# A change to a kernel

A Trainium2 kernel in raw Bass. Each change is traced through the code before it is run; then its result is given, and at the end why.

## The inputs

From the reference program:

~~~python
D_MODEL = 1024
BATCH = 1
SEQ = 512
DEPTH = 1
CHUNK = 64
Q_BLOCK = 128
FOX_HEADS = 8
FOX_HEAD_DIM = 64
FOX_WIDTH = FOX_HEADS * FOX_HEAD_DIM
DIFF_HEADS = 4
DIFF_HALF_DIM = 64
DIFF_HEAD_DIM = 2 * DIFF_HALF_DIM
DIFF_WIDTH = DIFF_HEADS * DIFF_HEAD_DIM
MIX_WIDTH = FOX_WIDTH + DIFF_WIDTH
IN_COLS = 3 * FOX_WIDTH + FOX_HEADS + 3 * DIFF_WIDTH
PEER_HEADS = 8
PEER_N_KEYS = 128
PEER_N_EXPERTS = PEER_N_KEYS * PEER_N_KEYS
PEER_HALF_DIM = 128
PEER_QUERY_DIM = 2 * PEER_HALF_DIM
PEER_TOPK = 16
PEER_TOKEN_BLOCK = 128
RMS_EPS = 1e-6
kernel_name = "hybrid_fox_diffattn_peer_block"
_drawn_inputs = setup_inputs
def setup_inputs(seed: int = 0) -> dict:
    key = jax.random.key(seed)
    ks = jax.random.split(key, 17)
    f32 = jnp.float32
    n = lambda k, shape, sc: jax.random.normal(k, shape, f32) * sc
    return {
        "x": n(ks[0], (BATCH, SEQ, D_MODEL), 1.0),
        "norm1_g": 1.0 + n(ks[1], (DEPTH, D_MODEL), 0.02),
        "w_in": n(ks[2], (DEPTH, D_MODEL, IN_COLS), D_MODEL ** -0.5),
        "b_f": 2.5 + n(ks[3], (DEPTH, FOX_HEADS), 0.5),
        "lambda_q1": n(ks[4], (DEPTH, DIFF_HALF_DIM), 0.1),
        "lambda_k1": n(ks[5], (DEPTH, DIFF_HALF_DIM), 0.1),
        "lambda_q2": n(ks[6], (DEPTH, DIFF_HALF_DIM), 0.1),
        "lambda_k2": n(ks[7], (DEPTH, DIFF_HALF_DIM), 0.1),
        "subln_g": 1.0 + n(ks[8], (DEPTH, DIFF_HEAD_DIM), 0.02),
        "w_out": n(ks[9], (DEPTH, MIX_WIDTH, D_MODEL), MIX_WIDTH ** -0.5),
        "norm2_g": 1.0 + n(ks[10], (DEPTH, D_MODEL), 0.02),
        "peer_w_q": n(ks[11], (DEPTH, D_MODEL, PEER_HEADS * PEER_QUERY_DIM), D_MODEL ** -0.5),
        "peer_sub_keys": n(ks[12], (DEPTH, PEER_HEADS, 2, PEER_N_KEYS, PEER_HALF_DIM), PEER_HALF_DIM ** -0.5),
        "peer_u": n(ks[13], (DEPTH, PEER_N_EXPERTS, D_MODEL), D_MODEL ** -0.5),
        "peer_v": n(ks[14], (DEPTH, PEER_N_EXPERTS, D_MODEL), 0.5),
        "final_g": 1.0 + n(ks[15], (D_MODEL,), 0.02),
    }
def setup_inputs(seed=0):
    import zlib
    import numpy as np
    out = dict(_drawn_inputs(seed))
    spreads = {}
    factors = {}
    for name, (base, spread) in spreads.items():
        noise = np.random.default_rng([zlib.crc32(name.encode()), seed]).standard_normal(out[name].shape)
        drawn = base * np.exp(spread * noise) if base else spread * noise
        out[name] = __import__('jax').numpy.asarray(drawn.astype(out[name].dtype))
    for name, factor in factors.items():
        out[name] = (out[name] * factor).astype(out[name].dtype)
    return out
~~~

## The kernel

This version passes the check below. Parts that the changes do not touch are left out, as marked.

~~~python
import math
from contextlib import ExitStack
import concourse.bass as bass
from concourse import mybir
F32 = mybir.dt.float32
I32 = mybir.dt.int32
U32 = mybir.dt.uint32
ALU = mybir.AluOpType
ACT = mybir.ActivationFunctionType
AX = mybir.AxisListType.X
P = 128
HALF_BANK = 256
# ... lines 13 to 17 left out
GROUPS = [[0], [1, 2, 3]]
SEQ_TILES = 4
HOST_HEADS = 7
# ... lines 21 to 24 left out
TURN_LAG, VALUES_LAG = 3, 4
JOINS = 3
COLS = 4
# ... lines 28 to 30 left out
EARLY_PLACES = 6
EARLY_SLABS = 18
FORE_PLACES = 4
WARM_UPS = 12
# ... lines 35 to 40 stand in the diff
        return a.reshape(-1, P, a.shape[1]).transpose(1, 0, 2).reshape(P, -1)
    starts = [base + c for base in (0, FOX, 2 * FOX, 3 * FOX + heads, 4 * FOX + heads, 5 * FOX + heads)
              for c in range(0, FOX, HALF_BANK)]
    d = w_out.shape[0]
# ... lines 45 to 48 left out
def build(nc, x, x_cols, gain_cols, first_halves, slabs, f_cols, b_f, lambda_q1, lambda_k1, lambda_q2, lambda_k2, subln_g,
          norm2_g, sub_cols, peer_u, peer_v, peer_uv, final_g, out):
    _, SEQ, D = x.shape
    KC = D // P
    FH = b_f.shape[1]
    HD = lambda_q1.shape[1]
    DH = subln_g.shape[1]
    NDH = D // 2 // DH
    FW = FH * HD
    TILES = SEQ // P
    K1 = P
    PH = sub_cols.shape[1] // (2 * P)
    TOPK = 16
# ... lines 62 to 67 left out
    for kind, base in (("qa", 0), ("ka", FW), ("va", 2 * FW),
                       ("qb", 3 * FW + FH), ("kb", 4 * FW + FH), ("vb", 5 * FW + FH)):
        for c in range(0, FW, SLAB):
            in_kinds.append((kind, base + c, c))
    N_IN, N_OUT = len(in_kinds), (D // BANK) ** 2
# ... lines 73 to 85 left out
    def at_step(g, half, step):
        run = run_of(g, half)
        return run[step] if 0 <= step < len(run) else None
# ... lines 89 to 93 left out
    map_no = {tm: i for i, tm in enumerate(map_list)}
# ... lines 95 to 103 left out
        ps = []
# ... lines 105 to 110 left out
    def share(p):
        kind, tiles = p[0], len(GROUPS[p[1]]) if len(p) > 1 and p[0] != "attend" else 1
        if kind == "attend":
            _, g, half, step = p
            each = (len(items_of(half)) + VALUES_LAG) / (2 * len(items_of(half)))
# ... lines 116 to 125 left out
    def woven(a, b):
        def placed(ps):
            total, at, out = sum(share(p) for p in ps), 0.0, []
            for p in ps:
                at += share(p)
                out.append((at / total, p))
            return out
        return [p for _, p in sorted(placed(a) + placed(b), key=lambda x: x[0])]
    def pieces_of(g):
        tiles, last = GROUPS[g], GROUPS[g][-1]
        ps = [("norm1", g, tiles[0])] if g == 0 else []
# ... lines 137 to 143 left out
        fox, dif = [], []
# ... lines 145 to 149 left out
            fox += [("selq", g, t + 1) for t in tiles[:-1] if s == FH * tiles.index(t) + 2]
            fox += [("mixT", g, t, 0) for t in tiles[:-1] if s == over(t, 0) + 2]
        for s in range(steps_of(g, 1)):
            dif += [("attend", g, 1, s)]
            dif += [("mix", g, t) for t in tiles if s == over(t, 1)]
            dif += [("mixT", g, last, 0)] if s == 2 else []
            dif += [("mixT", g, t, 1) for t in tiles[:-1] if s == over(t, 1) + 3]
        first_out = [("outproj", g, s, t) for s in range(N_OUT // 2) for t in tiles]
        if g == 0:
            ps += woven(fox, keyed) + [("turn", g, VALUE_SLABS[0] - 1), ("lamrow",)]
# ... lines 160 to 166 stand in the diff
                    ps += [("mixT", g, t, 1)]
                ps += [("outproj", g, s, t)]
                if g == 0 and s == N_OUT // 2:
                    ps += [("factors", g)]
                if s == N_OUT - 1 and t == tiles[0]:
                    ps += [("norm2", g, t)]
        ps += [("hT", g, tiles[0])]
        for t in tiles[1:]:
# ... lines 175 to 184 left out
    GRP = TOPK // COLS
    SLOTS = HOST_HEADS * GRP
    GAPS = 2 * COLS + 1
# ... lines 188 to 191 left out
    total, at = sum(share(p) for p in later), 0.0
# ... lines 193 to 203 left out
        for step, p in ((0, ("query", g_late, 2 * hd)), (2, ("query", g_late, 2 * hd + 1)), (4, ("keys", g_late, hd))):
# ... lines 205 to 216 left out
        elif kind in ("forget", "lamrow", "query"):
# ... lines 218 to 246 left out
    with ExitStack() as ctx:
        def sb(name, shape, dt=F32):
            return ctx.enter_context(nc.sbuf_tensor(name, shape, dt))
        def sem(name):
            return ctx.enter_context(nc.semaphore(name))
# ... lines 252 to 261 left out
        qT = store[:, q_at:k_at].rearrange("p (c n) -> p c n", c=KC)
        kv_t = store[:, k_at:k_at + KC * SEQ].rearrange("p (c n) -> p c n", c=KC)
# ... lines 264 to 267 left out
        hn = sb("hn", [P, D])
# ... lines 269 to 275 left out
        mix = mix_mem[:, 0:D]
# ... lines 277 to 293 left out
        selq = mix_mem[:, D:D + FH * P].rearrange("p (a b n) -> p a b n", a=FH // 2, b=2)
        caug = sb("caug", [P, SEQ])
# ... lines 296 to 307 left out
        stat1 = sb("stat1", [P, 3 * later])
        factor_diag = fin[:, 0:later * P]
        factor_rows = fin[:, later * P:2 * later * P]
        ones_block = fin[:, D - P:D]
# ... lines 312 to 318 stand in the diff
        cand = sb("cand", [P, TOPK, TOPK])
        top_v = sb("top_v", [P, TOPK])
        top_p = sb("top_p", [P, TOPK], U32)
        top_hl = sb("top_hl", [P, 2, TOPK], U32)
        onehot = sb("onehot", [P, 2 * TOPK, TOPK])
        cand_w = onehot[:, 0:TOPK, :]
# ... lines 325 to 334 stand in the diff
        slab_mem = [m[:, k * KC * SLAB:(k + 1) * KC * SLAB]
                    for m in (w_ring[:, :, :, :].rearrange("p s c n -> p (s c n)"),
                              v_ring[:, :, :].rearrange("p a b -> p (a b)"),
                              u_ring[:, :, :].rearrange("p a b -> p (a b)")) for k in range(2)]
        assert len(slab_mem) == EARLY_PLACES
        slab_mem += [map_mem[:, k * KC * SLAB:(k + 1) * KC * SLAB] for k in range(2)]
# ... lines 341 to 348 left out
        EARLY_ROWS = len(row_mem) - 4
        row_mem += [store[:, 0:PH * 2 * K1], mix_mem[:, :]]
        RING = len(row_mem)
        row_mem += [m for flat in (w_flat, act_mem) for m in halves_of(flat)]
        FULL_RING = len(row_mem)
        FULL_FROM = LATE_EVERY * LATE_HEADS * COLS + FULL_RING
        place_rows, places = {}, []
        for i in range((HEADS - HOST_HEADS) * TOPK):
            if i < FULL_FROM:
                place = i % RING
            elif i < FULL_FROM + FULL_RING - RING:
                place = RING + i - FULL_FROM
            else:
                place = places[i - FULL_RING]
# ... lines 363 to 368 left out
        sc_b = [bank("sc0"), bank("sc1"), acc[1]]
# ... lines 370 to 387 left out
        pool_const = sem("pool_const")
# ... lines 389 to 397 left out
        selq_ready = sem("selq_ready")
        sc_full, sc_drained = sem("sc_full"), sem("sc_drained")
# ... lines 400 to 402 left out
        squares_in = sem("squares_in")
        c_ready = sem("c_ready")
        tr_full, tr_drained = sem("tr_full"), sem("tr_drained")
        pv_done = sem("pv_done")
# ... lines 407 to 412 stand in the diff
        dot_done = sem("dot_done")
        gelu_done = sem("gelu_done")
        coef_done = sem("coef_done")
        diag_done = sem("diag_done")
# ... lines 417 to 445 left out
        def slab_view(n, sl):
# ... lines 447 to 449 left out
            return w.rearrange("p (c n) -> p c n", c=KC)
        HOSTED = HOST_HEADS * TOPK
        def row_place(n, c):
            i = TOPK * n + c - HOSTED
            return places[i], place_rows[places[i]].index(i) + 1
        def u_row(n, c):
            return row_mem[row_place(n, c)[0]][:, 0:D]
        def v_row(n, c):
# ... lines 458 to 469 stand in the diff
        @block.sync
        def _(sp):
            sp.dma_start(gain_c[:, :], gain_cols).then_inc(g1_in, 16)
            sp.dma_start(xs[:, :], x_cols[0]).then_inc(xt_in, 16)
            def load_slab(n):
                g, sl = slab_order[n]
                place, before = slab_place(n)
# ... lines 477 to 480 left out
                sp.dma_start(slab_mem[place], slabs[sl]).then_inc(slab_in[place], 16)
# ... lines 482 to 499 left out
            sp.dma_start(g2b[:, :], norm2_g.broadcast_to([P, D])).then_inc(gains_in, 16)
# ... lines 501 to 505 left out
            sp.dma_start(gfb[:, :], final_g.rearrange("(a n) -> a n", a=1).broadcast_to([P, D])).then_inc(out_done, 16)
# ... lines 507 to 516 left out
            sp.wait_ge(last_scaled, 1)
            sp.dma_start(out[0, SEQ - P:SEQ, 0:BANK], fin[:, 0:BANK]).then_inc(out_done, 16)
            sp.wait_ge(out_done, 16 * (TILES + 2))
        @block.gpsimd
        def _(pool):
# ... lines 522 to 529 stand in the diff
                                    base=0, pattern=[[-1, P]], channel_multiplier=1).then_inc(pool_const, 1)
            def gather_u(n, c):
                if n or c >= U_RING:
                    pool.wait_ge(dot_done, TOPK * n + c + 1 - U_RING)
# ... lines 534 to 536 left out
            def gather_v(n, c):
                if n or c >= V_RING:
                    pool.wait_ge(v_used, TOPK * n + c + 1 - V_RING)
                nc.gpsimd.indirect_dma_start(
                    out=v_ring[:, c % V_RING, :], out_offset=None, in_=peer_v[0],
                    in_offset=bass.IndirectOffsetOnAxis(ap=eidx[n % 3][:, c:c + 1], axis=0)).then_inc(v_in[c % V_RING], 16)
            def gather_row(n, c):
                place, lap = row_place(n, c)
                if lap > 1:
                    pool.wait_ge(v_used, HOSTED + place_rows[place][lap - 2] + 1)
                elif place == 0:
                    pool.wait_ge(pv_done, len(item_list))
# ... lines 549 to 554 stand in the diff
                nc.gpsimd.indirect_dma_start(
                    out=row_mem[place], out_offset=None, in_=peer_uv,
                    in_offset=bass.IndirectOffsetOnAxis(ap=eidx[n % 3][:, c:c + 1], axis=0)).then_inc(row_in[place], 16)
            def numbers_of(n):
                pool.wait_ge(topk_step, TK * n + TK_IDX)
            numbers_of(0)
            for c in range(COLS):
# ... lines 562 to 564 left out
            for n in range(HOST_HEADS):
                for c in range(TOPK):
                    ahead = TOPK * n + c + COLS
                    if ahead < HOSTED:
# ... lines 569 to 578 stand in the diff
            def mm_bank(name):
                n = mm_no[name]
                if n >= len(mm):
                    pe.wait_ge(*emptied(MM[n - len(mm)]))
# ... lines 583 to 626 left out
            def piece(kind, *p):
# ... lines 628 to 685 left out
                elif kind == "query":
# ... lines 687 to 691 left out
                    pe.wait_ge(*emptied(("hT", GROUPS[g][-1], 1)))
# ... lines 693 to 713 left out
            def attend(g, half, step):
                if step == 0 and (g, half) == (0, 1):
                    pe.wait_ge(*emptied(("turn", 0, VALUE_SLABS[0] - 1)))
                elif step == 0:
                    pe.wait_ge(*emptied(("project", g, N_IN // 2 * (half + 1) - 1, len(GROUPS[g]) - 1)))
                if half == 0:
                    scores(g, half, step)
                    turned_map(g, half, step)
                else:
                    turned_map(g, half, step)
                    scores(g, half, step)
                values(g, half, step)
            def scores(g, half, step):
                if at_step(g, half, step):
                    t, it = at_step(g, half, step)
                    nk, j = P * (t + 1), GROUPS[g].index(t)
                    if it == 0:
                        pe.wait_ge(selq_ready, 2 * (t + 1))
                    for m in maps_of(it):
                        k = map_no[(t, m)]
                        if k >= len(sc_b):
                            pe.wait_ge(sc_drained, k + 1 - len(sc_b))
                        bk = sc_b[k % len(sc_b)]
                        if m < FH:
                            lo, ch = HD * (m % 2), m // 2
                        else:
                            lo, ch = HD * ((m - FH) % 2), KC // 2 + (m - FH) // 2
                        mo = nc.tensor.matmul(bk[:, 0:nk], qT[lo:lo + HD, ch, j * P:(j + 1) * P], kv_t[lo:lo + HD, ch, 0:nk],
                                              start=True, stop=(m >= FH))
                        if m < FH:
                            mo = nc.tensor.matmul(bk[:, 0:nk], selq[lo:lo + 40, m // 2, t % 2, :], caug[lo:lo + 40, 0:nk], start=False, stop=True)
                        mo.then_inc(sc_full, 1)
            def turned_map(g, half, step):
                if at_step(g, half, step - TURN_LAG):
                    t, it = at_step(g, half, step - TURN_LAG)
                    k = item_no[(t, it)]
                    if it < FH:
                        pe.wait_ge(exp_done, map_no[(t, it)] + 1)
                    else:
                        pe.wait_ge(comb_done, 2 * (NDH * t + it - FH + 1))
# ... lines 754 to 767 left out
            def values(g, half, step):
                if at_step(g, half, step - VALUES_LAG):
                    t, it = at_step(g, half, step - VALUES_LAG)
# ... lines 771 to 774 left out
                    if g == 0 and it >= FH:
                        pe.wait_ge(*emptied(("project", 0, VALUE_SLABS[(it - FH) * DH // SLAB], 0)))
# ... lines 777 to 783 left out
            def peer_group(n, g0):
                for c in range(g0, g0 + COLS):
                    first = (n == HOST_HEADS or n % PH == 0) and c == 0
                    if first and n == HOST_HEADS:
                        pe.wait_ge(*emptied(MM[MM_HOSTED - 1]))
                        pe.wait_ge(*emptied(next(u for u in reversed(MM) if u[0] not in ON_SCALAR)))
                        pe.wait_ge(sc_drained, len(map_list))
                    elif first:
                        pe.wait_ge(acc_drained, 2 * (n // PH))
                    if first and n // PH == TILES - 1:
                        first = False
# ... lines 795 to 797 left out
                    place, lap = row_place(n, c)
                    pe.wait_ge(row_in[place], 16 * lap)
                    pe.wait_ge(diag_done, TOPK * n + c + 1 - HOSTED)
                    for half in range(2):
                        last = nc.tensor.matmul(acc[half][:, :], diag[:, c % COLS, :], v_row(n, c)[:, half * BANK:(half + 1) * BANK],
                                                start=first, stop=(n % PH == PH - 1 and c == TOPK - 1))
                    last.then_inc(v_used, 1)
# ... lines 805 to 811 stand in the diff
                for grp in range(GRP):
                    for gap in range(GAPS):
                        for p_ in pieces_in(n, grp, gap):
                            piece(*p_)
            for n in range(HOST_HEADS, HEADS):
                for grp in range(GRP):
                    peer_group(n, grp * COLS)
# ... lines 819 to 822 left out
        def _(act):
# ... lines 824 to 830 left out
            def root(dst, src, scale, count=None):
# ... lines 832 to 834 left out
                nc.scalar.activation(dst, src, ACT.Sqrt, scale=scale, bias=eps[:, 0:1]).then_inc(act_norm, 1)
            def norm_rows(kind, t, st):
                nc.scalar.activation(xs[:, :] if t else hn[:, :], h[:, t, :], ACT.Square,
                                     accum_out=stat[:, st:st + 1]).then_inc(squared, 1)
                act.wait_ge(squared, squares[(kind, t)])
                nc.scalar.activation(stat[:, st + 1:st + 2], stat[:, st:st + 1], ACT.Sqrt, scale=1.0 / D,
                                     bias=eps[:, 0:1]).then_inc(act_norm, 1)
# ... lines 842 to 844 left out
            def piece(kind, *p):
# ... lines 846 to 850 left out
                elif kind == "mix":
                    act.wait_ge(pv_done, item_no[(p[1], ITEMS - 1)] + 1)
                    for a in range(NDH):
                        last = nc.scalar.activation(xs[:, a * DH:(a + 1) * DH], o_b[:, a * DH:(a + 1) * DH], ACT.Square,
                                                    accum_out=stat[:, 8 + a:9 + a])
# ... lines 856 to 963 left out
                elif kind == "selq" and p[0]:
                    g, t = p
                    act.wait_ge(c_ready, 2 * (g + 1))
                    if t > 1:
                        act.wait_ge(sc_full, map_no[(t - 2, FH - 1)] + 1)
                    for odd in range(2):
                        own = HD * odd + 32
                        for a in range(FH // 2):
                            last = nc.scalar.activation(selq[own:own + FH, a, t % 2, :], c_all[:, t * P:(t + 1) * P], ACT.Copy,
                                                        scale=ident[0:FH, 2 * a + odd:2 * a + odd + 1])
                        last.then_inc(selq_ready, 1)
                elif kind == "attend":
                    g, half, step = p
                    if at_step(g, half, step - TURN_LAG):
                        t, it = at_step(g, half, step - TURN_LAG)
                        k, nk = item_no[(t, it)], P * (t + 1)
# ... lines 980 to 982 left out
                        nc.scalar.activation(pT[:, k % 2, 0:nk], tr_b[:, 0:nk], ACT.Copy).then_inc(tr_drained, 1)
                    if at_step(g, half, step):
                        t, it = at_step(g, half, step)
                        for m in maps_of(it):
                            k = map_no[(t, m)]
                            act.wait_ge(sc_drained, k + 1)
                            s = s_maps[:, k % S_RING, 0:P * (t + 1)]
                            nc.scalar.activation(s, s, ACT.Exp, scale=-1.0, bias=negmax[t % 2][:, m:m + 1],
                                                 accum_out=rowsum[t % 2][:, m:m + 1]).then_inc(exp_done, 1)
                        if half == 1:
# ... lines 993 to 996 left out
                            act.wait_ge(exp_done, map_no[(t, m2)] + 1)
                            if k >= JOINS:
                                act.wait_ge(tr_full, item_no[((k - JOINS) // NDH, FH + (k - JOINS) % NDH)] + 1)
                            nc.scalar.activation(first_diag[:, k % JOINS, :], ident[:, :], ACT.Copy,
                                                 scale=sums[:, m2:m2 + 1]).then_inc(comb_done, 1)
# ... lines 1002 to 1009 stand in the diff
            def peer_group(n, par, g0):
                gelu(n, par, g0)
                act.wait_ge(coef_done, GRP * n + g0 // COLS + 1)
                for c in range(COLS):
                    act.wait_ge(v_used, TOPK * n + g0 + c + 1 - COLS)
                    nc.scalar.activation(diag[:, c, :], ident[:, :], ACT.Copy,
                                         scale=coef[:, par, g0 + c:g0 + c + 1]).then_inc(diag_done, 1)
            def peer_last(n, par, g0):
                for c in range(g0, g0 + COLS):
                    act.wait_ge(dot_done, TOPK * n + c + 1)
                    nc.scalar.activation(gel[:, par, c:c + 1], hid[:, par, c:c + 1], ACT.Gelu).then_inc(gelu_done, 1)
                    act.wait_ge(coef_done, by_row(n, c))
                    act.wait_ge(v_used, TOPK * n + c + 1 - COLS)
                    nc.scalar.activation(diag[:, c - g0, :], ident[:, :], ACT.Copy,
                                         scale=coef[:, par, c:c + 1]).then_inc(diag_done, 1)
            def fin_last(t):
                nc.scalar.activation(stat[:, 7:8], eps[:, :], ACT.Sqrt)
                act.wait_ge(v_used, PH * TOPK * TILES)
                for half in range(2):
                    if half:
                        act.wait_ge(last_made, 1)
                    nc.scalar.activation(xs[:, half * BANK:(half + 1) * BANK], acc[half][:, :], ACT.Square,
                                         accum_out=stat[:, 8 + half:9 + half]).then_inc(last_squared, 1)
                act.wait_ge(fin_step, FIN * t + 1)
                nc.scalar.activation(stat[:, 7:8], stat[:, 10:11], ACT.Sqrt, scale=1.0 / D, bias=eps[:, 0:1]).then_inc(fin_root, 1)
                act.wait_ge(fin_step, FIN * t + 2)
                nc.scalar.activation(fin[:, 0:BANK], fin[:, 0:BANK], ACT.Copy, scale=fin_inv[:, 0:1]).then_inc(last_scaled, 1)
            def fin_rt(t):
                act.wait_ge(fin_step, FIN * t + 1)
# ... lines 1039 to 1057 stand in the diff
                    if n == HEADS - 1 and grp >= GRP - 2:
                        peer_last(n, n % 2, grp * COLS)
                        continue
                    peer_group(n, n % 2, grp * COLS)
                    if n % PH == 0 and grp == 0:
                        fin_rt(n // PH - 1)
                    if grp == 2 and n + 1 < HEADS:
# ... lines 1065 to 1070 left out
        def _(dve):
# ... lines 1072 to 1192 left out
            def attend(g, half, step):
# ... lines 1194 to 1206 left out
                if half == 0 and at_step(g, half, step - VALUES_LAG):
                    t, it = at_step(g, half, step - VALUES_LAG)
# ... lines 1209 to 1217 left out
            def after_topk(n, k):
                dve.wait_ge(topk_step, TK * n + k)
            def topk_first(n, par):
                dve.wait_ge(*emptied(("keys", n % PH, n // PH)))
                def after(k):
                    after_topk(n, k)
                s1 = [key_sc[:, n, 0:K1], key_sc[:, n, K1:2 * K1]]
                for q in range(2):
                    nc.vector.max(tk_v[:, q, 0:8], s1[q]).then_inc(topk_step, 1)
                for q in range(2):
                    after(q + 1)
                    nc.vector.match_replace(tk_w[:, q, :], tk_v[:, q, 0:8], s1[q], -HUGE).then_inc(topk_step, 1)
                for q in range(2):
                    nc.vector.max_index(tk_i[:, q, 0:8], tk_v[:, q, 0:8], s1[q]).then_inc(topk_step, 1)
                for q in range(2):
                    after(q + 3)
                    nc.vector.max(tk_v[:, q, 8:16], tk_w[:, q, :]).then_inc(topk_step, 1)
                for q in range(2):
                    after(q + 7)
                    nc.vector.max_index(tk_i[:, q, 8:16], tk_v[:, q, 8:16], tk_w[:, q, :]).then_inc(topk_step, 1)
                nc.vector.tensor_tensor(out=cand[:, :, :], in0=tk_v[:, 0, :].unsqueeze(2).broadcast_to([P, TOPK, TOPK]),
                                        in1=tk_v[:, 1, :].unsqueeze(1).broadcast_to([P, TOPK, TOPK]),
                                        op=ALU.add).then_inc(topk_step, 1)
            def topk_second(n, par, part):
                def after(k):
                    after_topk(n, k)
                cf = cand[:, :, :].rearrange("p a b -> p (a b)")
                wf_ = cand_w[:, :, :].rearrange("p a b -> p (a b)")
                if part == 0:
                    after(11)
                    nc.vector.max(top_v[:, 0:8], cf).then_inc(topk_step, 1)
                elif part == 1:
                    after(12)
                    nc.vector.match_replace(wf_, top_v[:, 0:8], cf, -HUGE).then_inc(topk_step, 1)
                    nc.vector.max_index(top_p[:, 0:8], top_v[:, 0:8], cf).then_inc(topk_step, 1)
                elif part == 2:
                    after(13)
                    nc.vector.max(top_v[:, 8:16], wf_).then_inc(topk_step, 1)
                elif part == 3:
# ... lines 1257 to 1305 stand in the diff
                    dve.wait_ge(row_in[place], 16 * lap)
                    nc.vector.tensor_tensor_reduce(out=u_row(n, c), in0=u_row(n, c), in1=hn[:, :],
# ... lines 1308 to 1319 stand in the diff
                if n or c:
                    dve.wait_ge(v_used, TOPK * n + c)
                ht = h[:, n // PH, :]
                nc.vector.scalar_tensor_tensor(out=ht, in0=v_ring[:, c % V_RING, :], scalar=coef[:, par, c:c + 1], in1=ht,
                                               op0=ALU.mult, op1=ALU.add).then_inc(v_used, 1)
            def hn_tile(t):
                ht = h[:, t, :] if isinstance(t, int) else h[:, bass.ds(t, 1), :].rearrange("p a n -> p (a n)")
                rt = rstd2[:, t:t + 1] if isinstance(t, int) else rstd2[:, bass.ds(t, 1)]
                nc.vector.scalar_tensor_tensor(out=hn[:, :], in0=ht, scalar=rt, in1=g2b[:, :], op0=ALU.mult, op1=ALU.mult).then_inc(hn_ready, 1)
                dve.wait_ge(hn_ready, t + 1)
            def fin_last(t):
# ... lines 1331 to 1334 left out
                for half in (1, 0):
# ... lines 1336 to 1338 left out
                    nc.vector.tensor_tensor(out=fin[:, cols], in0=acc[half][:, :], in1=gfb[:, cols], op=ALU.mult).then_inc(last_made, 1)
                dve.wait_ge(last_squared, 2)
                nc.vector.tensor_tensor(out=stat[:, 10:11], in0=stat[:, 8:9], in1=stat[:, 9:10], op=ALU.add).then_inc(fin_step, 1)
                dve.wait_ge(fin_root, t + 1)
                nc.vector.reciprocal(fin_inv[:, :], stat[:, 7:8]).then_inc(fin_step, 1)
                dve.wait_ge(fin_step, FIN * t + 2)
                dve.wait_ge(last_made, 2)
                nc.vector.tensor_scalar(fin[:, BANK:D], fin[:, BANK:D], fin_inv[:, 0:1], None, ALU.mult).then_inc(fin_step, 1)
            def fin_tile(t):
# ... lines 1348 to 1351 left out
                for half in range(2):
                    cols = slice(half * BANK, (half + 1) * BANK)
                    ht = h[:, t, cols] if isinstance(t, int) else h[:, bass.ds(t, 1), cols].rearrange("p a n -> p (a n)")
                    nc.vector.tensor_tensor(out=fin[:, cols], in0=acc[half][:, :], in1=ht, op=ALU.add).then_inc(acc_drained, 1)
                dve.wait_ge(acc_drained, 2 * t + 2)
                nc.vector.tensor_tensor_reduce(out=xs[:, :], in0=fin[:, :], in1=fin[:, :], scale=1.0, scalar=0.0,
                                               op0=ALU.mult, op1=ALU.add, accum_out=stat[:, 6:7]).then_inc(fin_step, 1)
                dve.wait_ge(fin_root, t + 1)
                nc.vector.reciprocal(fin_inv[:, :], stat[:, 7:8]).then_inc(fin_step, 1)
                dve.wait_ge(fin_step, FIN * t + 2)
                nc.vector.scalar_tensor_tensor(out=fin[:, :], in0=fin[:, :], scalar=fin_inv[:, 0:1], in1=gfb[:, :],
                                               op0=ALU.mult, op1=ALU.mult).then_inc(fin_step, 1)
# ... lines 1364 to 1367 left out
            nc.vector.memset(selq[:, :, :, :], 0.0)
            link(nc.vector.memset(caug[:, :], 0.0))
            dve.wait_ge(g1_in, 16)
            dve.wait_ge(xt_in, 16)
            for hf in range(2):
                nc.vector.tensor_tensor(out=actT[:, 4 * hf:4 * hf + 4, 0:P],
# ... lines 1374 to 1380 stand in the diff
                                      half_of(lo // HD).unsqueeze(2).unsqueeze(3).broadcast_to([FH, FH // 2, 2, P]))
            link(nc.vector.tensor_copy(dist[:, :], fin[:, 0:SEQ].bitcast(I32)))
            link(nc.vector.scalar_tensor_tensor(out=dist[:, :], in0=dist[:, :], scalar=-1.0, in1=dist[:, :], op0=ALU.mult, op1=ALU.max))
            link(nc.vector.tensor_scalar(dist[0:CHUNK, SEQ - CHUNK:SEQ], dist[0:CHUNK, SEQ - CHUNK:SEQ], BIG, None, ALU.add))
# ... lines 1385 to 1400 left out
            def later_cols():
# ... lines 1402 to 1404 left out
                for c in range(KC):
                    nc.vector.scalar_tensor_tensor(out=actT[:, c, :].rearrange("p (t n) -> p t n", t=later),
                                                   in0=v_all[:, 1:TILES, c * P:(c + 1) * P], scalar=g1c[:, c:c + 1], in1=rows,
                                                   op0=ALU.mult, op1=ALU.mult).then_inc(cols_ready, 1)
            hn_tile(0)
            topk_all(0, 0)
            later_cols()
            for n in range(HOST_HEADS):
# ... lines 1413 to 1419 stand in the diff
                            topk_second(n + 1, 1 - par, gap)
                        elif gap == GAPS - 1:
# ... lines 1422 to 1436 stand in the diff
                    hn_tile(t)
                for grp in range(GRP):
# ... lines 1439 to 1445 stand in the diff
                    if grp == 0 and n + 1 < HEADS:
                        if n == HOST_HEADS:
                            topk_first(n + 1, 1 - par)
                        for part in range(PARTS):
                            topk_second(n + 1, 1 - par, part)
                    elif grp == 3:
# ... lines 1452 to 1484 left out
~~~

## The check

Each version is built for the chip and then run in the instruction-level simulator with its race detector on. The run must end, and the outputs must be finite and agree with the reference within bounds. A version can fail by a data race, a semaphore race, a deadlock, NaN or inf, wrong values, a read of memory that it has not written, or a refusal by the build. The simulator fills memory that was never written with NaN and refuses most reads of bytes that still belong to an earlier tile.

## Change 1, to the kernel above

~~~diff
--- before.py
+++ after.py
@@ -35,6 +35,7 @@
 S_RING = 6
 LATE_HEADS = 4
 LATE_EVERY = 5
+BEHIND = 2
 FOX = 512
 def weight_slabs(w_in, w_out, peer_w_q, heads):
     def rows(a):
@@ -160,7 +161,11 @@
             ps += woven(dif, [("project", g, s, 0) for s in VALUE_SLABS] + first_out)
         else:
             ps += woven(fox, projections(g, N_IN // 2, N_IN))
-            ps += woven(dif, first_out)
+            at = [dif.index(("mix", g, t)) + 1 for t in tiles]
+            each = len(first_out) // len(tiles)
+            for i in reversed(range(len(tiles))):
+                dif[at[i]:at[i]] = first_out[i * each:(i + 1) * each]
+            ps += dif
         for s in range(N_OUT // 2, N_OUT):
             for t in tiles:
                 if s == N_OUT // 2 and t == last:
@@ -312,7 +317,8 @@
         negmax = [sb(f"negmax{i}", [P, MAPS]) for i in range(2)]
         rowsum = [sb(f"rowsum{i}", [P, MAPS]) for i in range(2)]
         rinv = [sb(f"rinv{i}", [P, MAPS]) for i in range(2)]
-        iota_i = sb("iota_i", [P, 16], I32)
+        place_tags = sb("place_tags", [P, 2, TOPK], U32)
+        place_bits = sb("place_bits", [P, 2, TOPK], U32)
         tk_v = sb("tk_v", [P, 2, TOPK])
         tk_i = sb("tk_i", [P, 2, TOPK], U32)
         tk_w = sb("tk_w", [P, 2, K1])
@@ -325,10 +331,10 @@
         picked = sb("picked", [P, 2, TOPK])
         eidx = [sb(f"eidx{i}", [P, TOPK], I32) for i in range(3)]
         gneg = sb("gneg", [P, 1])
-        gexp = sb("gexp", [P, TOPK])
+        gexp = sb("gexp", [P, 2, TOPK])
+        gate_inv = sb("gate_inv", [P, 2])
         fin_inv = sb("fin_inv", [P, 1])
         gsum = sb("gsum", [P, 1])
-        gate = sb("gate", [P, 2, TOPK])
         hid = sb("hid", [P, 2, TOPK])
         gel = sb("gel", [P, 2, TOPK])
         coef = sb("coef", [P, 2, TOPK])
@@ -407,6 +413,7 @@
         o_drained = sem("o_drained")
         topk_step = sem("topk_step")
         gexp_done = sem("gexp_done")
+        gneg_done = sem("gneg_done")
         u_in = [sem(f"u_in{i}") for i in range(U_RING)]
         v_in = [sem(f"v_in{i}") for i in range(V_RING)]
         row_in = [sem(f"row_in{i}") for i in range(FULL_RING)]
@@ -458,12 +465,15 @@
             return row_mem[row_place(n, c)[0]][:, D:2 * D]
         def by_row(n, c):
             return GRP * n + GRP - 2 + c - (GRP - 2) * COLS + 1
+        def group_at(k):
+            return k // GRP, k // GRP % 2, k % GRP * COLS
         def pieces_in(n, grp, gap):
             return AFTER[(n * GRP + grp) * GAPS + gap]
-        TK = 25
-        TK_IDX = 22
-        TK_NEG = 23
+        TK = 22
+        TK_IDX = 21
         PARTS = 9
+        UNITS = (TOPK << 8, 1 << 8)
+        assert UNITS[1] >= K1
         FIN = 3
         assert PARTS == GAPS
         block = ctx.enter_context(nc.Block())
@@ -522,8 +532,10 @@
             nc.gpsimd.memset(ident[:, :], 0.0).then_inc(pool_const, 1)
             nc.gpsimd.memset(causal[:, :], 0.0).then_inc(pool_const, 1)
             nc.gpsimd.iota(fin[:, 0:SEQ].bitcast(I32), pattern=[[1, SEQ]], base=-(SEQ - P), channel_multiplier=-1).then_inc(pool_const, 1)
-            nc.gpsimd.iota(iota_i[:, :], pattern=[[1, TOPK]], base=0, channel_multiplier=0).then_inc(pool_const, 1)
-            pool.wait_ge(pool_const, 4)
+            for side, unit in enumerate(UNITS):
+                nc.gpsimd.iota(place_tags[:, side, :].bitcast(I32), pattern=[[unit, TOPK]], base=0, channel_multiplier=0).then_inc(pool_const, 1)
+                nc.gpsimd.memset(place_bits[:, side, :].bitcast(I32), (TOPK - 1) * unit).then_inc(pool_const, 1)
+            pool.wait_ge(pool_const, 7)
             nc.gpsimd.affine_select(out=ident[:, :], in_=ident[:, :], compare_op=ALU.not_equal, fill=1.0,
                                     base=0, pattern=[[-1, P]], channel_multiplier=1).then_inc(pool_const, 1)
             nc.gpsimd.affine_select(out=causal[:, SEQ - P:SEQ], in_=causal[:, SEQ - P:SEQ], compare_op=ALU.is_ge, fill=-BIG,
@@ -549,6 +561,7 @@
                 elif place == EARLY_ROWS:
                     pool.wait_ge(mm_full, mm_done(("mixT", TILES - 1, 1)))
                     pool.wait_ge(dot_done, HOSTED)
+                elif place == EARLY_ROWS + 2:
                     pool.wait_ge(v_used, HOSTED)
                 elif place == RING:
                     pool.wait_ge(mm_full, len(MM))
@@ -569,10 +582,16 @@
                         if ahead % TOPK == 0:
                             numbers_of(n + 1)
                         gather_u(ahead // TOPK, ahead % TOPK)
-                    gather_v(n, c)
+                    if TOPK * n + c >= (BEHIND - 1) * COLS:
+                        gather_v(*divmod(TOPK * n + c - (BEHIND - 1) * COLS, TOPK))
+            numbers_of(HOST_HEADS)
+            for c in range((BEHIND - 1) * COLS):
+                gather_row(HOST_HEADS, c)
+                gather_v(*divmod(HOSTED - (BEHIND - 1) * COLS + c, TOPK))
             for n in range(HOST_HEADS, HEADS):
-                numbers_of(n)
-                for c in range(TOPK):
+                if n > HOST_HEADS:
+                    numbers_of(n)
+                for c in range((BEHIND - 1) * COLS if n == HOST_HEADS else 0, TOPK):
                     gather_row(n, c)
         @block.tensor
         def _(pe):
@@ -805,7 +824,7 @@
             pe.wait_ge(zeros_ready, 1)
             for _ in range(WARM_UPS):
                 nc.tensor.matmul(o_b[:, 0:P], map_mem[:, 0:P], map_mem[:, 0:P], start=True, stop=True)
-            pe.wait_ge(pool_const, 6)
+            pe.wait_ge(pool_const, 9)
             for p_ in BEFORE:
                 piece(*p_)
             for n in range(HOST_HEADS):
@@ -1002,8 +1021,12 @@
                             nc.scalar.activation(diag[:, k % JOINS, :], lam_ident, ACT.Copy,
                                                  scale=sums[:, m1:m1 + 1]).then_inc(comb_done, 1)
             def gate_exp(n):
-                act.wait_ge(topk_step, TK * n + TK_NEG)
-                nc.scalar.activation(gexp[:, :], top_v[:, :], ACT.Exp, bias=gneg[:, 0:1], accum_out=gsum[:, 0:1]).then_inc(gexp_done, 1)
+                act.wait_ge(topk_step, TK * n + TK_IDX)
+                nc.scalar.activation(gneg[:, :], top_v[:, 0:1], ACT.Copy, scale=-1.0).then_inc(gneg_done, 1)
+                if n > 1:
+                    act.wait_ge(coef_done, GRP * (n - 1))
+                act.wait_ge(gneg_done, n + 1)
+                nc.scalar.activation(gexp[:, n % 2, :], top_v[:, :], ACT.Exp, bias=gneg[:, 0:1], accum_out=gsum[:, 0:1]).then_inc(gexp_done, 1)
             def gelu(n, par, g0):
                 act.wait_ge(dot_done, TOPK * n + g0 + COLS)
                 nc.scalar.activation(gel[:, par, g0:g0 + COLS], hid[:, par, g0:g0 + COLS], ACT.Gelu).then_inc(gelu_done, 1)
@@ -1039,19 +1062,20 @@
                 nc.scalar.activation(stat[:, 7:8], stat[:, 6:7], ACT.Sqrt, scale=1.0 / D, bias=eps[:, 0:1]).then_inc(fin_root, 1)
             act.wait_ge(eps_ready, 1)
             nc.scalar.activation(fin_inv[:, :], eps[:, :], ACT.Sqrt)
-            act.wait_ge(pool_const, 6)
+            act.wait_ge(pool_const, 9)
             for p_ in BEFORE:
                 piece(*p_)
             gate_exp(0)
             for n in range(HOST_HEADS):
                 for grp in range(GRP):
                     for gap in range(GAPS):
-                        if gap == 2 * COLS - 2:
-                            gelu(n, n % 2, grp * COLS)
+                        if gap == COLS and (n or grp):
+                            gelu(*group_at(GRP * n + grp - 1))
                         for p_ in pieces_in(n, grp, gap):
                             piece(*p_)
                     if grp == 2:
                         gate_exp(n + 1)
+            gelu(*group_at(GRP * HOST_HEADS - 1))
             act.wait_ge(tr_full, len(item_list))
             for n in range(HOST_HEADS, HEADS):
                 for grp in range(GRP):
@@ -1257,49 +1281,40 @@
                     after(15)
                     nc.vector.max_index(top_p[:, 8:16], top_v[:, 8:16], wf_).then_inc(topk_step, 1)
                 elif part == 4:
+                    nc.vector.tensor_tensor(out=tk_i[:, :, :], in0=tk_i[:, :, :], in1=place_tags[:, :, :], op=ALU.bitwise_or).then_inc(topk_step, 1)
                     after(16)
-                    nc.vector.tensor_scalar(top_hl[:, 0, :], top_p[:, :], 4, None, ALU.logical_shift_right).then_inc(topk_step, 1)
-                    nc.vector.tensor_scalar(top_hl[:, 1, :], top_p[:, :], 15, None, ALU.bitwise_and).then_inc(topk_step, 1)
+                    nc.vector.scalar_tensor_tensor(out=top_hl[:, :, :], in0=top_p[:, :].unsqueeze(1).broadcast_to([P, 2, TOPK]), scalar=8,
+                                                   in1=place_bits[:, :, :], op0=ALU.logical_shift_left, op1=ALU.bitwise_and).then_inc(topk_step, 1)
                 elif part == 5:
                     after(18)
-                    nc.vector.tensor_tensor(out=onehot[:, :, :], in0=top_hl[:, :, :].rearrange("p a b -> p (a b)").unsqueeze(2).broadcast_to([P, 2 * TOPK, TOPK]),
-                                            in1=iota_i[:, :].unsqueeze(1).broadcast_to([P, 2 * TOPK, TOPK]),
-                                            op=ALU.is_equal).then_inc(topk_step, 1)
+                    nc.vector.tensor_tensor(out=onehot[:, :, :].bitcast(U32).rearrange("p (a b) c -> p a b c", a=2),
+                                            in0=top_hl[:, :, :].unsqueeze(3).broadcast_to([P, 2, TOPK, TOPK]),
+                                            in1=tk_i[:, :, :].unsqueeze(2).broadcast_to([P, 2, TOPK, TOPK]),
+                                            op=ALU.bitwise_xor).then_inc(topk_step, 1)
                 elif part == 6:
                     after(19)
-                    oh = onehot[:, :, :].rearrange("p (a b) c -> p a b c", a=2)
-                    nc.vector.tensor_tensor(out=oh, in0=oh, in1=tk_i[:, :, :].unsqueeze(2).broadcast_to([P, 2, TOPK, TOPK]),
-                                            op=ALU.mult).then_inc(topk_step, 1)
+                    nc.vector.tensor_reduce(picked[:, :, :].rearrange("p a b -> p (a b)"), onehot[:, :, :].bitcast(U32), AX, ALU.min).then_inc(topk_step, 1)
                 elif part == 7:
                     after(20)
-                    nc.vector.tensor_reduce(picked[:, :, :].rearrange("p a b -> p (a b)"), onehot[:, :, :], AX, ALU.add).then_inc(topk_step, 1)
-                else:
-                    after(21)
                     if n >= 3:
                         dve.wait_ge(v_used, TOPK * (n - 2))
                     nc.vector.scalar_tensor_tensor(out=eidx[n % 3][:, :], in0=picked[:, 0, :], scalar=float(K1), in1=picked[:, 1, :],
                                                    op0=ALU.mult, op1=ALU.add).then_inc(topk_step, 1)
-                    nc.vector.tensor_scalar(gneg[:, :], top_v[:, 0:1], -1.0, None, ALU.mult).then_inc(topk_step, 1)
             def topk_gates(n, par):
-                def after(k):
-                    after_topk(n, k)
                 dve.wait_ge(gexp_done, n + 1)
-                nc.vector.reciprocal(gsum[:, :], gsum[:, :]).then_inc(topk_step, 1)
-                after(24)
-                nc.vector.tensor_scalar(gate[:, par, :], gexp[:, :], gsum[:, 0:1], None, ALU.mult).then_inc(topk_step, 1)
-                after(25)
+                nc.vector.reciprocal(gate_inv[:, par:par + 1], gsum[:, :]).then_inc(topk_step, 1)
+                after_topk(n, 22)
             def dot(n, par, c):
                 dve.wait_ge(u_in[c % U_RING], 16 * (TOPK // U_RING) * n + 16 * (c // U_RING + 1))
                 nc.vector.tensor_tensor_reduce(out=u_ring[:, c % U_RING, :], in0=u_ring[:, c % U_RING, :], in1=hn[:, :],
                                                scale=1.0, scalar=0.0, op0=ALU.mult, op1=ALU.add,
                                                accum_out=hid[:, par, c:c + 1]).then_inc(dot_done, 1)
-            def row_dots(n, par, g0):
-                for c in range(g0, g0 + COLS):
-                    place, lap = row_place(n, c)
-                    dve.wait_ge(row_in[place], 16 * lap)
-                    nc.vector.tensor_tensor_reduce(out=u_row(n, c), in0=u_row(n, c), in1=hn[:, :],
-                                                   scale=1.0, scalar=0.0, op0=ALU.mult, op1=ALU.add,
-                                                   accum_out=hid[:, par, c:c + 1]).then_inc(dot_done, 1)
+            def row_dot(n, par, c):
+                place, lap = row_place(n, c)
+                dve.wait_ge(row_in[place], 16 * lap)
+                nc.vector.tensor_tensor_reduce(out=u_row(n, c), in0=u_row(n, c), in1=hn[:, :],
+                                               scale=1.0, scalar=0.0, op0=ALU.mult, op1=ALU.add,
+                                               accum_out=hid[:, par, c:c + 1]).then_inc(dot_done, 1)
             def last_rows(n, par, g0):
                 for c in range(g0, g0 + COLS):
                     place, lap = row_place(n, c)
@@ -1308,12 +1323,12 @@
                                                    scale=1.0, scalar=0.0, op0=ALU.mult, op1=ALU.add,
                                                    accum_out=hid[:, par, c:c + 1]).then_inc(dot_done, 1)
                     dve.wait_ge(gelu_done, by_row(n, c))
-                    nc.vector.tensor_tensor(out=coef[:, par, c:c + 1], in0=gel[:, par, c:c + 1],
-                                            in1=gate[:, par, c:c + 1], op=ALU.mult).then_inc(coef_done, 1)
+                    nc.vector.scalar_tensor_tensor(out=coef[:, par, c:c + 1], in0=gel[:, par, c:c + 1], scalar=gate_inv[:, par:par + 1],
+                                                   in1=gexp[:, par, c:c + 1], op0=ALU.mult, op1=ALU.mult).then_inc(coef_done, 1)
             def coefs(n, par, g0):
                 dve.wait_ge(gelu_done, GRP * n + g0 // COLS + 1)
-                nc.vector.tensor_tensor(out=coef[:, par, g0:g0 + COLS], in0=gel[:, par, g0:g0 + COLS],
-                                        in1=gate[:, par, g0:g0 + COLS], op=ALU.mult).then_inc(coef_done, 1)
+                nc.vector.scalar_tensor_tensor(out=coef[:, par, g0:g0 + COLS], in0=gel[:, par, g0:g0 + COLS], scalar=gate_inv[:, par:par + 1],
+                                               in1=gexp[:, par, g0:g0 + COLS], op0=ALU.mult, op1=ALU.mult).then_inc(coef_done, 1)
             def add_row(n, par, c):
                 dve.wait_ge(v_in[c % V_RING], 16 * (TOPK // V_RING) * n + 16 * (c // V_RING + 1))
                 dve.wait_ge(coef_done, GRP * n + c // COLS + 1)
@@ -1374,7 +1389,7 @@
                                         in0=xs[:, hf * BANK:(hf + 1) * BANK].rearrange("p (c n) -> p c n", c=4),
                                         in1=g1c[:, 4 * hf:4 * hf + 4].unsqueeze(2).broadcast_to([P, 4, P]),
                                         op=ALU.mult).then_inc(xt_ready, 1)
-            dve.wait_ge(pool_const, 6)
+            dve.wait_ge(pool_const, 9)
             for lo in (0, HD):
                 nc.vector.memset(caug[lo + 32:lo + 40, :], 1.0)
                 nc.vector.tensor_copy(selq[lo:lo + FH, :, :, :],
@@ -1413,7 +1428,7 @@
                 par = n % 2
                 for grp in range(GRP):
                     k = GRP * n + grp
-                    behind = ((k - 1) // GRP, (k - 1) // GRP % 2, (k - 1) % GRP * COLS)
+                    behind = group_at(k - BEHIND)
                     for gap in range(GAPS):
                         c = gap // 2
                         if grp == 1:
@@ -1422,15 +1437,12 @@
                             next_head(n, par, grp)
                         if gap % 2 == 0 and gap < GAPS - 1:
                             dot(n, par, grp * COLS + c)
-                        elif gap < GAPS - 1 and k > 0:
+                        elif gap < GAPS - 1 and k >= BEHIND:
                             if c == 0:
                                 coefs(*behind)
                             add_row(behind[0], behind[1], behind[2] + c)
                         for p_ in pieces_in(n, grp, gap):
                             piece(*p_)
-            coefs(n, par, grp * COLS)
-            for c in range(COLS):
-                add_row(n, par, grp * COLS + c)
             for n in range(HOST_HEADS, HEADS):
                 t, par = n // PH, n % 2
                 if n % PH == 0:
@@ -1439,7 +1451,17 @@
                     if n == HEADS - 1 and grp >= GRP - 2:
                         last_rows(n, par, grp * COLS)
                         continue
-                    row_dots(n, par, grp * COLS)
+                    if n == HOST_HEADS and grp == 0:
+                        for k in range(GRP * HOST_HEADS - BEHIND, GRP * HOST_HEADS):
+                            behind = group_at(k)
+                            coefs(*behind)
+                            for c in range(COLS):
+                                if k == GRP * HOST_HEADS - BEHIND:
+                                    row_dot(n, par, c)
+                                add_row(behind[0], behind[1], behind[2] + c)
+                    else:
+                        for c in range(grp * COLS, grp * COLS + COLS):
+                            row_dot(n, par, c)
                     coefs(n, par, grp * COLS)
                     if n % PH == 0 and grp == 0:
                         fin_tile(t - 1)
~~~

### Trace

1. Hunks in order.
- `BEHIND = 2` is a new constant.
- The g=1 piece order places `first_out` in `dif` after each `mix`.
- `iota_i` and `gate` go. `place_tags`, `place_bits`, `gate_inv` and a two-slot `gexp` come.
- `gneg_done` is added, `group_at` is added, TK goes 25 to 22, TK_IDX 22 to 21.
- Pool constants change and the waits go 6 to 9.
- The `v_used` wait in `gather_row` moves from EARLY_ROWS to EARLY_ROWS+2.
- Pool gathers V rows four later, with a new tail.
- ACT computes gneg itself, and hosted gelu moves to the following group.
- DVE top-k parts 4 to 8 are rewritten, coefs use `gate_inv` and `gexp`, and the host tail is interleaved with `row_dot`.

2. Piece order. N_OUT = (1024/512)^2 = 4, so `first_out` has s=0,1 over tiles 1,2,3. Its entries are (0,1),(0,2),(0,3),(1,1),(1,2),(1,3), and each=2. After mix 1 come (0,1),(0,2); after mix 2, (0,3),(1,1); after mix 3, (1,2),(1,3). Does (0,2) run before its input, since mix 2 has not run? Slabs below N_OUT//2 were formerly woven from the start of `dif`, while `mixT` half 1 of the last tile appears only in the s=N_OUT//2 loop, so they take half 0. `mixT` (t,0) for tiles 1 and 2 is in `fox`; (3,0) is in `dif` at s == 2, before mix 2. The reversed insertion keeps the earlier indices valid. PE, ACT and DVE call the same hosted pieces. The slab and bank tables derived from them are left out.

3. pool_const. ident, causal and iota give 3; two sides times two give 7, matching `wait_ge(pool_const, 7)`. Two affine_selects give 9. The printed 6s on PE, ACT and DVE all became 9. DVE's wait precedes `topk_all(0, 0)`, so tags and bits are written before they are read.

4. topk_step. `topk_first` makes 2+2+2+2+2+1 = 11. Part 0 gives 12, part 1 gives 14, part 2 gives 15, part 3 gives 16, part 4 gives 17 and 18, part 5 gives 19, part 6 gives 20, part 7 gives 21 and the reciprocal 22. TK and TK_IDX agree. Part 8 matches no branch and is empty. XOR waits 18, covering both the OR and `top_hl`. The OR needs `tk_i` of steps 5, 6, 9 and 10, and part 3's `after(15)` covers them. `cand_w` aliases `onehot`: its last reader is step 16, and XOR has waited 18. The next head's match_replace writes it after step 20, waited in part 7.

5. Arithmetic. p is 0..255. p<<8 AND 15*4096 is the high nibble times 4096; AND 15*256 is the low nibble times 256. Tags are j*4096|idx and j*256|idx with idx<128. XOR on a match leaves idx; on a mismatch it is at least 256. The minimum is idx. Values stay below 65536, while the Trainium skill's vector page makes fp32 exact below 2^24, so the reduce and eidx = first*128+second are exact. Could the immediate 8 be taken as a float pattern? The page on DVE scalar operands says bit-vector immediates are raw 32-bit patterns; how the builder encodes the integer 8 in `scalar_tensor_tensor` is not printed, a residual risk. All tensors of these ops are U32, and the memset and iota views are I32 in SBUF, including the bitcast output.

6. Gate path. `gate_exp(n)` waits 22n+21, so top_v is final and head n-1's reciprocal (step 22n) has read gsum. gneg is written by ACT; exp waits `gneg_done` n+1. The previous exp's read of gneg precedes `gexp_done`, which the reciprocal waited for. The next top_v write comes after `topk_gates(n)` waited gexp_done. gexp[n%2] was read by head n-2's coefs; `coef_done >= 4(n-1)` covers exactly heads 0..n-2. For n=7, 24 is needed; coefs of group 23 issue at k=25, head 6 grp 1, before ACT needs them. For n=2, 4 is needed: group 3 at k=5, and gate_exp(2) is after k=6. gate_inv for head n+1 is written around grp 3, after group 4n-1 was used at k=4n+1, with coef_done waited by add_row. `after_topk(n, 22)` closes its write before coefs read it.

7. Gelu timing. At k, gap 4, ACT computes group k-1. DVE coefs of k-2 at gap 1 of k wait gelu_done k-1, supplied at gap 4 of k-1. At k=2 the wait is 1, supplied in k=1. Group 27's gelu follows the loop and gives 28. Is gel overwritten too soon? The same slot returns eight groups later; dot_done then follows add_rows that waited on the old coef_done. hid likewise: DVE has waited gelu_done.

8. Pool versus DVE in the hosted part. gather_v(j) is at i=j+4, after gather_u(j+8), which waits dot_done >= j+9-U_RING. DVE reaches add_row(j) having issued dots through j+8, so no cycle. For j=0 nine dots precede it. gather_v(j) waits v_used j+1-V_RING, all earlier rows. numbers_of(n+1) at i=16n+12 needs the next head's top-k, which ACT's gate wait places by grp 2; rows DVE adds there are in group 4n, and V gathers reach 16n+7. First and middle trips hold; `next_head` and the grp==1 branch are partly left out.

9. Tail. The loop ends with gather_v(107). Then come pairs gather_row(7,c), gather_v(108+c). DVE at k=26: coefs, then row_dot(7,c), add_row(104+c). With a four-deep ring, gather_v(108) needs v_used 105, which add_row(104) gives after row_dot 0, which needs only gather_row(7,0). Each next pair follows alike. Then k=27 adds 108..111. gather_row at place 0 waits pv_done of all items; hosted pieces supply that without these rows. A place of EARLY_ROWS+2 at or below 3 would wait v_used 112 and block; this requires EARLY_ROWS <= 1. The list construction is left out; map_mem alone holds two 2048-element slabs, suggesting at least two.

10. Moved wait. Places EARLY_ROWS and +1 now have only dot_done 112 beside the `mm_full` wait. That is enough if those two are u_ring, whose last reader and writer are the dots, and +2,+3 are v_ring. The split of four into 2+2 fits rings of four D-rows, but the lines are left out.

11. v_used has DVE increments to 112 and PE increments later. Formerly dot_done 116 implied the last add_row; now row dots precede it. PE needs diag_done, ACT needs coef_done 29 first, and `coefs(7)` is on DVE's strict FIFO after add_row(111). A held-back completion there would need DVE to finish out of order; the skill gives strict FIFO. Pool's wait for 112 keeps its meaning.

12. eidx reuse: head 9 writes slot 0 after v_used >= 112, so the late V gathers of head 6 have landed. hn is still tile 0 for head 7. The tensor sizes per partition change by -64-128+256+64+8 = +136 bytes; the total cannot be formed.

13. Nothing printed breaks. The riskiest new access is the early gather into ring memory at EARLY_ROWS, closed by `pool.wait_ge(dot_done, HOSTED)` if the place is u_ring. Behind it stands the integer immediate of the shift. The forecast is a pass.

Verdict before the run: it passes the check (chance of passing: 82 in 100).

### Result

The version passed the check. It also gave the right result on a Trainium2 chip.

## Why change 1 passed

A near version deadlocked:

~~~text
DeadlockException: Deadlock detected!
simulate(): machine quiescent with 8 timeline(s) still parked — deadlock:
  Core 0: PL waits for PE, PE waits for PL.
  Core 0: PL is stuck at I-1071 (RegisterMove, just before kernel.py:552): v_used (Sem177) is 104 and must be >= 105. PE I-4325 (Matmult, kernel.py:826) would add 1, but comes 2 instructions after I-4323, where PE is stuck; 407 more instructions would add to it.
  Core 0: PE is stuck at I-4323 (EventSemaphore, just before kernel.py:826): row_in0 (Sem159) is 0 and must be >= 16. PL I-1089 (DMACopy, kernel.py:568) would add 16, but comes 10 instructions after I-1071, where PL is stuck; 31 more instructions would add to it.
[cut]
~~~

From that version to this one (the hunks that bear on the fault; one other is left out):

~~~diff
--- before.py
+++ after.py
@@ -585,9 +585,12 @@
                     if TOPK * n + c >= (BEHIND - 1) * COLS:
                         gather_v(*divmod(TOPK * n + c - (BEHIND - 1) * COLS, TOPK))
-            for i in range(HOSTED - (BEHIND - 1) * COLS, HOSTED):
-                gather_v(*divmod(i, TOPK))
+            numbers_of(HOST_HEADS)
+            for c in range((BEHIND - 1) * COLS):
+                gather_row(HOST_HEADS, c)
+                gather_v(*divmod(HOSTED - (BEHIND - 1) * COLS + c, TOPK))
             for n in range(HOST_HEADS, HEADS):
-                numbers_of(n)
-                for c in range(TOPK):
+                if n > HOST_HEADS:
+                    numbers_of(n)
+                for c in range((BEHIND - 1) * COLS if n == HOST_HEADS else 0, TOPK):
                     gather_row(n, c)
         @block.tensor
~~~

The easiest place to break is the handover from V rows to whole rows. With `BEHIND` at 2, DVE reaches the tail with 104 rows added. At group 26 it issues `row_dot(n, par, c)` before `add_row(behind[0], behind[1], behind[2] + c)`. Each row dot waits for its own row gather, and each add for its V row. Pool's `gather_v` of row 108 waits for `v_used` 105, which only the add of row 104 can give at that point.

The version holds because Pool's tail issues `gather_row(HOST_HEADS, c)` before the `gather_v` of row 108 + c, so each row dot has its data before the ring needs the next add.

The near version issued all four V gathers first. Its message fits: Pool is stuck with `v_used` at 104, needing 105, and `row_in0` is 0 because its DMA comes ten instructions later on Pool. The message names PE as the other party, since PE waits for the same `row_in0` and its matmul would also add to `v_used`. The increment due next is DVE's; DVE's parked line is likely in the cut part. The deciding rule shows in the message, which places each missing increment behind the instruction where its engine is stuck: each engine meets its waits in program order, so a gather behind a blocked wait is never issued.

The trace in hindsight. The forecast was right. Step 9 decided it: `gather_v(108)` needs `v_used` 105, given after row dot 0, which needs only row 0's gather. Steps 2, 8, 9 and 10 rested partly on left-out lines: bank tables, `next_head`, the value of `EARLY_ROWS`, and which ring backs which place. The pass settles, for the simulator, that no early place among the first four blocks on `v_used` 112 and that the moved wait raced nothing. The correct chip run separately supports the integer shift immediate of step 5, whose encoding was left open.

To carry over. When a consumer is made to lag and its drain is interleaved with the next phase's work, list the producer queue's gathers and the consumer's waits in order across the handover, and check that no gather needed first sits behind a ring wait that the consumer has yet to satisfy.
